# A change to a kernel

A Trainium2 kernel in Tile. Each change is traced through the code before it is run; then its result is given, and at the end why.

## The reference

~~~python
import jax, jax.numpy as jnp
from jax import lax
import numpy as np
D_MODEL = 4096
BATCH = 1
SEQ = 256
DEPTH = 1
N_BRANCHES = 2
POOL_WIDTH = D_MODEL // 2
CONV_WIDTH = D_MODEL // 2
POOL_WINDOWS = (2, 4, 8, 16)
N_POOL_GROUPS = len(POOL_WINDOWS)
POOL_GROUP_DIM = POOL_WIDTH // N_POOL_GROUPS
CONV_K = 3
NORM_EPS = 1e-6
SPLIT_SIZES = (POOL_WIDTH, POOL_WIDTH, CONV_WIDTH, CONV_WIDTH, CONV_WIDTH, CONV_WIDTH,
               N_BRANCHES * D_MODEL)
PROJ_WIDTH = sum(SPLIT_SIZES)
SPLIT_POINTS = tuple(int(v) for v in np.cumsum(SPLIT_SIZES)[:-1])
kernel_name = "hybrid_pool_shortconv_gated_merge"
def rmsnorm(x, w):
    xf = x.astype(jnp.float32)
    y = xf * lax.rsqrt(jnp.mean(xf * xf, axis=-1, keepdims=True) + NORM_EPS)
    return (y * w.astype(jnp.float32)).astype(x.dtype)
def causal_multiscale_pool(u, pool_w, pool_scale):
    b, s, _ = u.shape
    ug = u.reshape(b, s, N_POOL_GROUPS, POOL_GROUP_DIM).astype(jnp.float32)
    cs = lax.cumsum(ug, axis=1)
    cs_pad = jnp.concatenate([jnp.zeros((b, 1, N_POOL_GROUPS, POOL_GROUP_DIM), jnp.float32), cs], axis=1)
    t1 = jnp.arange(1, s + 1, dtype=jnp.float32)
    pooled = []
    for g, w in enumerate(POOL_WINDOWS):
        upper = cs_pad[:, 1:, g]
        lower = jnp.concatenate([jnp.zeros((b, w - 1, POOL_GROUP_DIM), jnp.float32),
                                 cs_pad[:, : s + 1 - w, g]], axis=1)
        count = jnp.minimum(t1, jnp.float32(w))[None, :, None]
        pooled.append((upper - lower) / count - ug[:, :, g])
    pooled = jnp.stack(pooled, axis=2).astype(u.dtype)
    mixed = jnp.einsum('bsgc,gcd->bsgd', pooled, pool_w)
    return mixed.reshape(b, s, POOL_WIDTH) * pool_scale
def causal_gated_shortconv(u, b_gate, c_gate, conv_w, conv_b):
    s = u.shape[1]
    v = c_gate * u
    vpad = jnp.pad(v, ((0, 0), (CONV_K - 1, 0), (0, 0)))
    y = conv_b + sum(conv_w[k] * vpad[:, k:k + s] for k in range(CONV_K))
    return b_gate * y
def setup_inputs(seed: int = 0) -> dict:
    key = jax.random.key(seed)
    ks = jax.random.split(key, 11)
    d = D_MODEL
    x = jax.random.normal(ks[0], (BATCH, SEQ, d), jnp.float32)
    norm_w = 1.0 + 0.02 * jax.random.normal(ks[1], (DEPTH, d), jnp.float32)
    w_in = jax.random.normal(ks[2], (DEPTH, d, PROJ_WIDTH), jnp.float32) * d ** -0.5
    pool_w = jax.random.normal(ks[3], (DEPTH, N_POOL_GROUPS, POOL_GROUP_DIM, POOL_GROUP_DIM), jnp.float32) * POOL_GROUP_DIM ** -0.5
    pool_scale = 1.0 + 0.1 * jax.random.normal(ks[4], (DEPTH, POOL_WIDTH), jnp.float32)
    conv_w = jax.random.normal(ks[5], (DEPTH, CONV_K, CONV_WIDTH), jnp.float32) * CONV_K ** -0.5
    conv_b = 0.02 * jax.random.normal(ks[6], (DEPTH, CONV_WIDTH), jnp.float32)
    gate_b = 0.02 * jax.random.normal(ks[7], (DEPTH, N_BRANCHES, d), jnp.float32)
    w_branch = jax.random.normal(ks[8], (DEPTH, N_BRANCHES, POOL_WIDTH, d), jnp.float32) * POOL_WIDTH ** -0.5
    w_out = jax.random.normal(ks[9], (DEPTH, d, d), jnp.float32) * d ** -0.5
    final_norm_w = 1.0 + 0.02 * jax.random.normal(ks[10], (d,), jnp.float32)
    return {"x": x, "norm_w": norm_w, "w_in": w_in, "pool_w": pool_w,
            "pool_scale": pool_scale, "conv_w": conv_w, "conv_b": conv_b,
            "gate_b": gate_b, "w_branch": w_branch, "w_out": w_out,
            "final_norm_w": final_norm_w}
def reference(x, norm_w, w_in, pool_w, pool_scale, conv_w, conv_b, gate_b, w_branch, w_out, final_norm_w):
    b, s, d = x.shape
    for l in range(DEPTH):
        h = rmsnorm(x, norm_w[l])
        proj = jnp.einsum('bsd,de->bse', h, w_in[l])
        u_p, z_p, u_c, b_c, c_c, z_c, g_logit = jnp.split(proj, SPLIT_POINTS, axis=-1)
        y_pool = causal_multiscale_pool(u_p, pool_w[l], pool_scale[l]) * jax.nn.silu(z_p)
        y_conv = causal_gated_shortconv(u_c, b_c, c_c, conv_w[l], conv_b[l]) * jax.nn.silu(z_c)
        ys = jnp.stack([y_pool, y_conv], axis=2)
        br = jnp.einsum('bsnc,ncd->bsnd', ys, w_branch[l])
        gates = jax.nn.sigmoid(g_logit.reshape(b, s, N_BRANCHES, d) + gate_b[l])
        merged = jnp.sum(gates * br, axis=2)
        x = x + jnp.einsum('bsd,de->bse', merged, w_out[l])
    return rmsnorm(x, final_norm_w)
_drawn_inputs = setup_inputs
def setup_inputs(seed=0):
    import zlib
    import numpy as np
    out = dict(_drawn_inputs(seed))
    spreads = {}
    factors = {'norm_w': 3.857, 'conv_b': 40.237, 'gate_b': 8.0, 'final_norm_w': 8.125, 'pool_scale': 8.0}
    for name, (base, spread) in spreads.items():
        noise = np.random.default_rng([zlib.crc32(name.encode()), seed]).standard_normal(out[name].shape)
        drawn = base * np.exp(spread * noise) if base else spread * noise
        out[name] = __import__('jax').numpy.asarray(drawn.astype(out[name].dtype))
    for name, factor in factors.items():
        out[name] = (out[name] * factor).astype(out[name].dtype)
    return out
~~~

## The kernel

This version passes the check below. Parts that the changes do not touch are left out, as marked.

~~~python
from collections import deque
from contextlib import ExitStack
import concourse.bass as bass
import concourse.tile as tile
from concourse import mybir
from concourse.masks import make_identity
from concourse._compat import with_exitstack
F32 = mybir.dt.float32
F32R = mybir.dt.float32r
BF16 = mybir.dt.bfloat16
AF = mybir.ActivationFunctionType
ALU = mybir.AluOpType
P = 128
T = 256
D = 4096
HALF = D // 2
NU = 1024
NH = 512
EPS = 1e-6
WINDOWS = (2, 4, 8, 16)
KB = 256
NP_X, NS_X = 10, 6
NP_Y, NS_Y = 6, 2
RING = 60
NRAW = 3
AHEAD = 3
TICK = 6
WARM = 10
TAIL = 3
@with_exitstack
def hybrid_block(ctx: ExitStack, tc: tile.TileContext, x, norm_w, w_in, pool_w, pool_scale,
# ... lines 32 to 36 left out
    def act(dst, src, func=AF.Copy, **kw):
        return pin(nc.scalar.activation(dst, src, func, **kw))
    def tt(dst, a, b, op):
        return pin(nc.vector.tensor_tensor(out=dst, in0=a, in1=b, op=op))
    def mul(dst, a, b):
        return tt(dst, a, b, ALU.mult)
    def add(dst, a, b):
        return tt(dst, a, b, ALU.add)
    def sub(dst, a, b):
        return tt(dst, a, b, ALU.subtract)
    def stt(dst, a, s, b, op0, op1, **kw):
        return pin(nc.vector.scalar_tensor_tensor(out=dst, in0=a, scalar=s, in1=b, op0=op0, op1=op1, **kw))
    def load(dst, src):
        return pin(nc.sync.dma_start(dst, src))
    def move(dst, src):
        return pin(nc.gpsimd.dma_start(dst, src))
    const = ctx.enter_context(tc.tile_pool(name="const", bufs=1))
    PSUM = bass.MemoryType.PSUM
    psum = ctx.enter_context(tc.tile_pool(name="psum", bufs=1, space=PSUM))
    dram = ctx.enter_context(tc.tile_pool(name="dram", bufs=1, space=bass.MemoryType.DRAM))
    def sb(name, shape, dt=F32):
        return const.tile(shape, dt, name=name)
# ... lines 59 to 61 left out
    R = sb("R", [P, 2, NU])
    E = sb("E", [P, 2, NU])
    Y = sb("Y", [P, 2, NU])
    V = sb("V", [P, 2, NH])
# ... lines 66 to 73 left out
    PE0 = psum.tile([P, 2, NH], F32, name="sums0")
    PE1 = [psum.tile([P, NH], F32, name=f"sums1{n}") for n in range(2)]
    PF = [psum.tile([P, NH], F32, name=f"shared{i}") for i in range(4)]
    gates_d = dram.tile([2, 4, P, 2, NU], F32, name="gates_d")
    y_d = dram.tile([2, 2, P, 4, 2, T], F32, name="y_d")
    m_d = dram.tile([4, P, 4, 2, T], F32, name="m_d")
    z_d = dram.tile([2, P, 2, NU], F32, name="z_d")
    o_d = dram.tile([3, P, 2, NU], F32, name="o_d")
    xrows = xf.rearrange("(t p) d -> p t d", p=P)
    xhome = (R, E, Y, R)
    def xs(a, b, t=None):
        q = xhome[a // NU]
        s = slice(a % NU, (b - 1) % NU + 1)
        return q[:, :, s] if t is None else q[:, t, s]
    def load_x(a, b, queue=None):
        pin((queue or nc.sync).dma_start(xs(a, b), xrows[:, :, a:b]))
    opening = ExitStack()
    ctx.enter_context(opening)
    op = opening.enter_context(tc.tile_pool(name="opening", bufs=1))
# ... lines 93 to 95 left out
    def p_slot(i):
        return arena[:, 4 * KB * i:4 * KB * (i + 1)].rearrange("p (a k t c) -> p a k t c", a=2, k=2, t=2)
    def s_slot(i):
        o = 4 * KB * NP_X + 7 * KB * i
        return arena[:, o:o + 7 * KB].rearrange("p (a o c) -> p a o c", a=2, o=7)
    def sp_slot(i):
        o = 4 * KB * NP_X + 7 * KB * i
        return arena[:, o:o + 4 * KB].rearrange("p (a k t c) -> p a k t c", a=2, k=2, t=2)
    Q3, Q5, Q6, Q7, A12, A22, A11, A21 = range(8)
    class Operand:
        def __init__(self, kind, view, region):
            self.kind, self.view, self.region = kind, view, region
            self.ready = False
    busy = {}
    class Ring:
        def __init__(self, size):
            self.size, self.head, self.live = size, 0, []
        def alloc(self, n):
            at = self.head if self.head + n <= self.size else 0
            for a, m, _ in self.live:
                if at < a + m and a < at + n:
                    return None
            if at == 0 and self.head + n > self.size and any(a >= self.head for a, _, _ in self.live):
                return None
            block = [at, n, False]
            self.live.append(block)
            self.head = at + n
            return block
        def release(self, block):
            block[2] = True
            while self.live and self.live[0][2]:
                self.live.pop(0)
    rg = Ring(RING)
    def piece(block, off, n):
        o = (block[0] + off) * KB
        return ring[:, o:o + n * KB]
    class Step:
        def __init__(self, unit, kind, src=None, op=None, **kw):
            self.unit, self.kind, self.src, self.op = unit, kind, src, op
            self.__dict__.update(kw)
            self.raw = None
            self.pre = []
        def micros(self):
            r = None if self.src is None else self.raw
            def both(block):
                self.h = piece(block, 0, 8).rearrange("p (k n) -> p k n", k=2)
                self.l = piece(block, 8, 8).rearrange("p (k n) -> p k n", k=2)
                self.block = block
                q = r.rearrange("p (k n) -> p k n", k=2)
                if self is steps[0]:
                    for k in range(2):
                        act(self.h[:, k], q[:, k])
                        sub(self.l[:, k], q[:, k], self.h[:, k].bitcast(F32))
                else:
                    act(self.h, q)
                    sub(self.l, q, self.h.bitcast(F32))
            if self.kind in "PN":
                return self.pre + [(16, None, both)]
            if self.kind == "S":
                q = r.rearrange("p (i n) -> p i n", i=4)
                tv = V
                def sums(_):
                    add(tv, q[:, 0:1].to_broadcast([P, 2, NH]), q[:, 1:3])
                def direct(block):
                    self.bd = block
                    self.dh = piece(block, 0, 6).rearrange("p (i n) -> p i n", i=3)
                    self.dl = piece(block, 6, 6).rearrange("p (i n) -> p i n", i=3)
                    act(self.dh, q[:, 1:4])
                    add(q[:, 0], tv[:, 0], q[:, 2])
                    sub(self.dl, q[:, 1:4], self.dh.bitcast(F32))
                    add(q[:, 1], q[:, 0], q[:, 3])
                def t13(block):
                    self.b13 = block
                    self.h13 = piece(block, 0, 4).rearrange("p (i n) -> p i n", i=2)
                    self.l13 = piece(block, 4, 4).rearrange("p (i n) -> p i n", i=2)
                    act(self.h13, tv)
                    sub(self.l13, tv, self.h13.bitcast(F32))
                def t24(block):
                    self.b24 = block
                    self.h24 = piece(block, 0, 4).rearrange("p (i n) -> p i n", i=2)
                    self.l24 = piece(block, 4, 4).rearrange("p (i n) -> p i n", i=2)
                    act(self.h24, q[:, 0:2])
                    sub(self.l24, q[:, 0:2], self.h24.bitcast(F32))
                return self.pre + [(0, None, sums), (12, None, direct), (8, None, t13), (8, None, t24)]
            if self.kind == "B":
                def parts(block):
                    self.block = block
                    self.h = piece(block, 0, 8).rearrange("p (t n) -> p t n", t=2)
                    self.l = piece(block, 8, 8).rearrange("p (t n) -> p t n", t=2)
                    act(self.h, R)
                    sub(self.l, R, self.h.bitcast(F32))
                return [(16, lambda: self.unit.flags.get("base"), parts)]
            if self.kind == "M":
                g = self.g
                e = E.rearrange("p a n -> p (a n)")[:, g * 1024:(g + 1) * 1024].rearrange(
                    "p (k t) -> p k t", k=4)
                def weights(block):
                    self.bw = block
                    self.h = piece(block, 0, 8).rearrange("p (k n) -> p k n", k=4)
                    self.l = piece(block, 8, 8).rearrange("p (k n) -> p k n", k=4)
                    q = r.rearrange("p (k n) -> p k n", k=4)
                    act(self.h, q)
                    sub(self.l, q, self.h.bitcast(F32))
                def pooled(block):
                    self.ba = block
                    self.ah = piece(block, 0, 4).rearrange("p (k t) -> p k t", k=4)
                    self.al = piece(block, 4, 4).rearrange("p (k t) -> p k t", k=4)
                    act(self.ah, e)
                    sub(self.al, e, self.ah.bitcast(F32))
                return [(16, None, weights), (8, lambda: self.unit.flags.get(f"pooled{g}"), pooled)]
        def groups(self):
            gs = []
            if self is steps[0]:
                for k in range(2):
                    for i in range(3):
                        for t in range(2):
                            for n in range(2):
                                cs = slice(n * NH, (n + 1) * NH)
                                ah, al = self.op.standing(k, t)
                                h, l = self.h[:, k, cs], self.l[:, k, cs]
                                gs.append([("E", t, n), [((ah, h), (al, h), (ah, l))[i]], None])
                gs[-1][2] = [self.block]
            elif self.kind in "PN":
                for t in self.toks:
                    for n in self.halves:
                        cs = slice(n * NH, (n + 1) * NH)
                        mm = {"E": [], "F": []}
                        for k in range(2):
                            ah, al = self.op.standing(k, t)
                            h, l = self.h[:, k, cs], self.l[:, k, cs]
                            mm["F" if self.kind == "N" and k == 0 else "E"] += [(ah, h), (ah, l), (al, h)]
                        gs += [[(b, t, n), mm[b], None] for b in "FE" if mm[b]]
                if self.final:
                    gs[-1][2] = [self.block]
            elif self.kind == "S":
                prods = {"M1": (A11, self.dh, self.dl, 0, ("F", 0, 0)),
                         "N3": (Q3, self.dh, self.dl, 1, ("E", 0, 0)),
                         "M2": (A12, self.dh, self.dl, 2, ("E", 0, 1)),
                         "N5": (Q5, self.h13, self.l13, 0, ("F", 0, 1)),
                         "N7": (Q7, self.h13, self.l13, 1, ("F", 1, 0)),
                         "N6": (Q6, self.h24, self.l24, 0, ("F", 1, 1)),
                         "N4": (A22, self.h24, self.l24, 1, ("E", 1, 1))}
                order = ("N3", "M2", "N4", "M1", "N5", "N7", "N6") if self.closing else (
                    "M1", "N3", "M2", "N5", "N7", "N6", "N4")
                v = self.op.view
                left = {id(self.bd): [self.bd, 3], id(self.b13): [self.b13, 2], id(self.b24): [self.b24, 2]}
                which = {"M1": self.bd, "N3": self.bd, "M2": self.bd, "N5": self.b13, "N7": self.b13,
                         "N6": self.b24, "N4": self.b24}
                for nm in order:
                    o, h, l, i, bank = prods[nm]
                    mm = [(v[:, 0, o], h[:, i]), (v[:, 0, o], l[:, i]), (v[:, 1, o], h[:, i])]
                    e = left[id(which[nm])]
                    e[1] -= 1
                    gs.append([bank, mm, [e[0]] if e[1] == 0 else None])
            return gs
    class Unit:
        def __init__(self, name, src, seq, ops, epi, scaled=False, before=None, dst=None):
            self.name, self.scaled, self.before, self.epi, self.dst = name, scaled, before, epi, dst or R
            self.flags = {}
            self.steps = []
            for kind, i in seq:
                if kind in "PSN":
                    self.steps.append(Step(self, kind, src(i).rearrange("(k p) n -> p k n", p=P), ops[i],
                                           toks=(0, 1), halves=(0, 1), final=True, closing=False))
                elif kind == "B":
                    self.steps.append(Step(self, "B", band=i))
                elif kind == "M":
                    self.steps.append(Step(self, "M", pw[i].rearrange("(k p) n -> p k n", p=P), g=i % 2))
            self.s = any(st.kind == "S" for st in self.steps)
            self.n = any(st.kind == "N" for st in self.steps)
            main = [st for st in self.steps if st.kind in "PSN"]
            if main[-1].kind == "S":
                main[-1].closing = True
            self.total, self.seen = {}, {}
            for st in main:
                if st.kind in "PN":
                    for t in range(2):
                        for n in range(2):
                            for k in "FE":
                                b = (k, t, n)
                                more = (6 if k == "E" else 0) if st.kind == "P" else 3
                                self.total[b] = self.total.get(b, 0) + more
                else:
                    for b in (("F", 0, 0), ("E", 0, 0), ("E", 0, 1), ("F", 0, 1), ("F", 1, 0), ("F", 1, 1),
                              ("E", 1, 1)):
                        self.total[b] = self.total.get(b, 0) + 3
        def closed(self, *banks):
            return all(self.seen.get(b, 0) == self.total.get(b, 0) for b in banks)
    SHARED = [("F", t, n) for t in range(2) for n in range(2)]
    def bank_of(b):
        kind, t, n = b
        return PF[2 * t + n] if kind == "F" else PE1[n] if t else PE0[:, n]
    def shared(i):
        return PF[i]
    def evacuate(u, t):
        dst = E if u.s or u.n else u.dst
        kw = dict(scale=rin[:, t:t + 1]) if u.scaled else {}
        if t == 0:
            act(dst[:, t], PE0.rearrange("p n c -> p (n c)"), **kw)
        else:
            for n in range(2):
                act(dst[:, t, n * NH:(n + 1) * NH], PE1[n], **kw)
    def join(u):
        u.flags["joined"] = True
        def q(t, n):
            return u.dst[:, t, n * NH:(n + 1) * NH]
        act(q(0, 1), shared(0))
        add(q(1, 0), q(0, 1), shared(3))
        add(q(1, 1), q(1, 0), shared(2))
        sub(q(0, 0), shared(1), q(1, 0))
        sub(q(1, 0), q(0, 0), shared(2))
    def combine(u):
# ... lines 308 to 316 left out
        u.flags["base"] = True
    def transposes(src, done):
        items = []
        for j in range(4):
            def f(j=j):
                for i in range(2):
                    for t in range(2):
                        c = (2 * j + i) * P
                        pin(nc.tensor.transpose(shared(j)[:, i * T + t * P:i * T + (t + 1) * P],
                                                src[:, t, c:c + P], ident))
                done(j)
            items.append(f)
        return items
    def pairs(items):
        return [lambda a=a, b=b: (a(), b()) for a, b in zip(items[::2], items[1::2])]
    def put(dst, src):
        for k in range(2):
            move(dst[:, :, 1 - k], src.rearrange("p (q k) t -> p q k t", k=2)[:, :, k])
    def chan(tile_):
        return tile_.rearrange("p a n -> p (a n)").rearrange("p (b t) -> p b t", t=T)
    def bankview(j):
        return shared(j).rearrange("p (b t) -> p b t", t=T)
    def gap(n):
        return [None] * n
    def sigmoid_mul():
        return gap(4) + [lambda: act(E, R, AF.Sigmoid)] + gap(1) + [lambda: mul(R, R, E)]
    units = []
    def make_ops(np_, ns_, p_regions, s_regions):
        ops = []
        for i in range(np_):
            r = p_regions[i]
            v = p_slot(r[1]) if r[0] == "p" else sp_slot(r[1])
            ops.append(Operand("P", v, r))
        for i in range(ns_):
            ops.append(Operand("S", s_slot(s_regions[i][1]), s_regions[i]))
        return ops
    def standing_p(o):
        return lambda k, t: (o.view[:, 0, 1 - k, t], o.view[:, 1, 1 - k, t])
# ... lines 355 to 362 left out
        o.standing = standing_p(o)
    def sequence(np_, ns_):
        ps, ss = list(range(np_)), list(range(np_, np_ + ns_))
        seq = [("P", ps.pop(0)) for _ in range(np_ - max(ns_ - 1, 0) if ns_ else np_)]
        while ss:
            seq.append(("S", ss.pop(0)))
            if ps:
                seq.append(("P", ps.pop(0)))
        return seq
    def spread_sequence(np_, ns_):
        ps, ss = list(range(np_)), list(range(np_, np_ + ns_))
        n = np_ + ns_
        at = {2 + (n - 3) * i // ns_ for i in range(ns_)}
        return [("S", ss.pop(0)) if i in at else ("P", ps.pop(0)) for i in range(n)]
# ... lines 377 to 380 left out
    def in_unit(name, col, epi, seq=None, **kw):
        def src(i):
            return win[2 * i * P:(2 * i + 2) * P, col:col + NU]
        units.append(Unit(name, src, seq or seq_x, x_ops, epi, scaled=True, **kw))
        return units[-1]
    def conv_units(c, first=False):
        base = 2 * HALF + c * NU
        def c_epi(u):
# ... lines 389 to 404 left out
        def gate(j):
            y = chan(Y)[:, 2 * j:2 * j + 2]
            mul(y, bankview(j), y)
        def z_epi(u):
            return sigmoid_mul() + [lambda: move(z_d[c], R)]
        def b_epi(u):
            return [lambda: move(E, z_d[c])] + gap(6) + [lambda: mul(R, R, E)] + gap(4) + transposes(R, gate) + [
                lambda: put(y_d[1, c], chan(Y))]
        in_unit(f"cu{c}", base, lambda u: [], seq=seq_0 if first else None, dst=Y)
        in_unit(f"cc{c}", base + 2 * HALF, c_epi)
        in_unit(f"cz{c}", base + 3 * HALF, z_epi)
        in_unit(f"cb{c}", base + HALF, b_epi)
    def pool_units(c):
        def z_epi(u):
            return sigmoid_mul() + [
                lambda: move(E[:, 0], pool_scale[0, None, c * NU:(c + 1) * NU].to_broadcast([P, NU]))
            ] + gap(5) + [lambda: mul(Y, R, E[:, 0:1].to_broadcast([P, 2, NU]))]
        in_unit(f"pz{c}", HALF + c * NU, z_epi)
        in_unit(f"pu{c}", c * NU, lambda u: [])
        return units[-1]
    def make_bands(c):
        if c == 0:
            pool = bands_open.enter_context(tc.tile_pool(name="bands", bufs=1))
            band_pool.update(cnt=pool.tile([P, 2], F32, name="cnt"),
                             bands=pool.tile([P, 2, T], F32R, name="bands"),
                             edge=pool.tile([P, 2, P], F32R, name="edge"),
                             ic=pool.tile([P, 16], F32, name="ic"))
# ... lines 432 to 452 left out
            pin(nc.vector.tensor_copy(bands[:, g, P:T], fb[:, P:T]))
    def band_sums(st):
        c = st.band
        for b in range(8):
            g = b // 4
            o = shared(b // 2)[:, (b % 2) * T:(b % 2 + 1) * T]
            cs = slice(b * P, (b + 1) * P)
            bands, edge = band_pool["bands"], band_pool["edge"]
            pin(nc.tensor.matmul(o, st.h[:, 0, cs], bands[:, g], start=True, stop=False))
            pin(nc.tensor.matmul(o, st.l[:, 0, cs], bands[:, g], start=False, stop=False))
            pin(nc.tensor.matmul(o[:, P:T], st.h[:, 1, cs], edge[:, g], start=False, stop=False))
            pin(nc.tensor.matmul(o[:, P:T], st.l[:, 1, cs], edge[:, g], start=False, stop=True))
        rg.release(st.block)
        e = chan(E)
        for i in range(2):
            w = WINDOWS[2 * c + i]
            for j in (2 * i, 2 * i + 1):
                act(e[:, 2 * j:2 * j + 2], bankview(j), scale=1.0 / w)
                mul(e[:, 2 * j:2 * j + 2, 0:w - 1], bankview(j)[:, :, 0:w - 1],
                    band_pool["ic"][:, None, 0:w - 1].to_broadcast([P, 2, w - 1]))
            st.unit.flags[f"pooled{i}"] = True
    def mix(st):
        g = st.g
        for t in range(2):
            o = shared(2 * g + t)
            ts = slice(t * P, (t + 1) * P)
            for k in range(4):
                for i, (a, b) in enumerate(((st.ah, st.h), (st.ah, st.l), (st.al, st.h))):
                    pin(nc.tensor.matmul(o, a[:, k, ts], b[:, k], start=(k, i) == (0, 0), stop=(k, i) == (3, 2)))
        rg.release(st.bw)
        rg.release(st.ba)
        cs = slice(g * NH, (g + 1) * NH)
        for t in range(2):
            mul(R[:, t, cs], shared(2 * g + t), Y[:, t, cs])
        if g == 1:
            c = st.c
            def copy(j):
                act(chan(E)[:, 2 * j:2 * j + 2], bankview(j))
            queue.extend(gap(3) + transposes(R, copy) + [lambda: put(y_d[0, c], chan(E))])
    def gate_unit(n, c, before=None):
        def start():
            if before:
                before()
            move(Y[:, 0], gate_b[0, n, None, c * NU:(c + 1) * NU].to_broadcast([P, NU]))
        def epi(u):
            return gap(2) + [lambda: add(R, R, Y[:, 0:1].to_broadcast([P, 2, NU]))] + gap(3) + [
                lambda: act(R, R, AF.Sigmoid), lambda: move(gates_d[n, c], R)]
        return in_unit(f"g{n}_{c}", 6 * HALF + n * D + c * NU, epi,
                       seq=seq_even if (n, c) != (0, 0) else None, before=start)
    def branch_unit(n, c):
        def epi(u):
            if n == 0:
                return gap(2) + [lambda: mul(Y, R, Y)]
            items = [lambda: move(E, gates_d[n, c])] + gap(7)
            def copy(j):
                act(chan(Y)[:, 2 * j:2 * j + 2], bankview(j))
            return items + [lambda: mul(R, R, E), None, lambda: add(R, R, Y)] + gap(5) + pairs(
                transposes(R, copy)) + [
                lambda: c < 3 and put(m_d[c], chan(Y)), lambda: merged.update({c: now[0] + (STORED if c < 3 else 0)})]
        def src(i):
            return wbr[n][2 * i * P:(2 * i + 2) * P, c * NU:(c + 1) * NU]
        units.append(Unit(f"b{n}_{c}", src, seq_y, y_ops[n], epi,
                          before=None if n else lambda: move(Y, gates_d[n, c])))
        return units[-1]
    merged = {}
    def out_unit(c):
        cs = slice(c * NU, (c + 1) * NU)
        def start():
            move(Y[:, 0], final_norm_w[None, cs].to_broadcast([P, NU]))
        def epi(u):
            def square():
                for t in range(2):
                    act(E[:, t], R[:, t], AF.Square, accum_out=ossq[:, t, c:c + 1])
            return [lambda: move(E, xrows[:, :, cs])] + gap(10) + [lambda: add(R, R, E)] + gap(3) + [
                square, lambda: mul(R, R, Y[:, 0:1].to_broadcast([P, 2, NU])), lambda: move(o_d[c], R)]
        def src(i):
            return wout[2 * i * P:(2 * i + 2) * P, cs]
        seq = seq_even if c else seq_x
        if c == 3:
            ps, ss = list(range(NP_X)), list(range(NP_X, NP_X + NS_X))
            at = {1 + (len(ps) + NS_X - TAIL - 2) * i // (NS_X - 1) for i in range(NS_X)}
            seq = [("S", ss.pop(0)) if i in at else ("P", ps.pop(0)) for i in range(NP_X + NS_X)]
        units.append(Unit(f"o{c}", src, seq, m_ops, epi, before=start))
        return units[-1]
    def fill_p(o, src):
        act(o.view[:, 0], src)
        sub(o.view[:, 1], src, o.view[:, 0].bitcast(F32))
        o.ready = True
    def sums_s(st):
        sub(st[:, Q5], st[:, A21], st[:, A22])
        sub(st[:, Q6], st[:, Q5], st[:, A11])
        sub(st[:, Q7], st[:, A11], st[:, A21])
        add(st[:, Q3], st[:, A12], st[:, Q6])
    def fill_s(o, st):
        sums_s(st)
        act(o.view[:, 0], st[:, 0:7])
        sub(o.view[:, 1], st[:, 0:7], o.view[:, 0].bitcast(F32))
        o.ready = True
# ... lines 551 to 571 left out
        def __init__(self, o, src, free, ready):
            self.o, self.free, self.ready, self.src = o, free, ready, src
            self.at = self.st = None
        def fetch(self, st):
            self.at, self.st = now[0], st
            move(st[:, 4:8].rearrange("p o c -> p (o c)"), self.src)
        def fill(self):
            if self.o.kind == "P":
                fill_p(self.o, self.st[:, 4:8].rearrange("p (k t) c -> p k t c", k=2))
            else:
                fill_s(self.o, self.st)
    class Direct:
        def __init__(self, o, src, free, ready):
            self.o, self.free, self.ready, self.src = o, free, ready, src
            self.at, self.st = None, None
        def fill(self):
            fill_direct(self.o, self.src)
    fills = deque()
    now = [0]
    LANDING, STORED = 6, 7
    def pop_fill(force=False):
        now[0] += 1
        if fills and fills[0].free():
            f = fills[0]
            if isinstance(f, Direct):
                if f.ready():
                    fills.popleft().fill()
                    return
                assert not force
            elif f.at is not None and (force or now[0] >= f.at + LANDING):
                fills.popleft().fill()
                return
        used = [f.st for f in fills if f.at is not None]
        nxt = next((f for f in fills if f.at is None), None)
        if nxt is None or isinstance(nxt, Direct) or not nxt.ready():
            return
        st = next((q for q in stages if not any(q is u for u in used)), None)
        if st is not None:
            nxt.fetch(st)
    def later(o, src, free, ready):
        fills.append(Fill(o, src, free, ready))
    conv_units(0, first=True)
    conv_units(1)
    with_band = []
    for c in range(2):
        with_band.append(pool_units(c))
    for n_, c_ in [(n_, c_) for c_ in range(4) for n_ in range(2)]:
        gate_unit(n_, c_)
    last_x = units[-1]
    for c in range(4):
        branch_unit(0, c)
        branch_unit(1, c)
    last_y = units[-2], units[-1]
    for c in range(4):
        out_unit(c)
    def insert(u, c, owner):
        main = u.steps
        b = Step(owner, "B", band=c)
        ms = [Step(owner, "M", pw[2 * c + g].rearrange("(k p) n -> p k n", p=P), g=g, c=c) for g in range(2)]
# ... lines 631 to 634 left out
        while ssteps:
            seq.append(ssteps.pop(0))
            if rest:
                seq.append(rest.pop(0))
        seq += rest
        for s in main:
            s.closing = False
        if seq[-1].kind == "S":
            seq[-1].closing = True
        u.steps = seq
    for c in range(2):
        i = units.index(with_band[c])
        insert(units[i + 1], c, units[i])
    steps = [s for u in units for s in u.steps]
    for u in units:
        for s in u.steps:
            s.host = u
    last = units[-1]
    assert all(s.kind == "P" for s in last.steps[-TAIL:])
    tail = last.steps[-TAIL:]
    def uses(o):
        return sum(1 for s in steps if s.op is o)
    for o in x_ops + y_ops[0] + y_ops[1] + m_ops:
        o.left = uses(o)
    def freed(prev):
        return lambda: prev is None or prev.left == 0
    by_region = {o.region: o for o in x_ops}
    rows = op.tile([P, P], F32, name="rows")
    ones = op.tile([P, P], F32, name="ones")
    rbc = op.tile([P, T], F32, name="rbc")
    std = op.tile([P, P], F32, name="std")
    extra = ring[:, (RING - NS_X) * KB:].rearrange("p (j a c) -> p j a c", j=NS_X, a=2) if NS_X else None
    rg.size = RING - NS_X
    warm = op.tile([P, 2 * P], BF16, name="warm")
    pin(nc.vector.memset(warm, 0.0))
    make_identity(nc, ident)
    pin(nc.gpsimd.memset(ones, 1.0))
    def warm_up(n):
        for _ in range(n):
            pin(nc.tensor.matmul(shared(3)[:, 0:2 * P], warm[:, 0:P], warm, start=True, stop=True))
    warm_up(WARM)
    rows_n = op.tile([32, P], F32, name="rows_n")
# ... lines 677 to 679 left out
    def params():
        pin(nc.tensor.transpose(shared(2)[:, 0:32], rows_n, ident[0:32, 0:32]))
        act(par_n, shared(2)[:, 0:32])
    def conv_params():
        pin(nc.tensor.transpose(shared(3)[:, 0:64], rows[0:64, :], ident[0:64, 0:64]))
        act(par, shared(3)[:, 0:64])
# ... lines 686 to 696 left out
    def square(c):
        for t in range(2):
            sl = xs(c * NH, (c + 1) * NH, t)
            junk = sa[:, 4 * t:4 * t + 4].rearrange("p o c -> p (o c)")
            if t == 0:
                act(junk, sl, AF.Square, accum_out=ssq[:, t, c:c + 1])
            else:
                stt(junk, sl, 1.0, sl, ALU.mult, ALU.mult, accum_out=ssq[:, t, c:c + 1])
    def diagonals():
        for t, q in enumerate((rows, std)):
            pin(nc.vector.tensor_scalar(out=q, in0=ident, scalar1=rin[:, t:t + 1], scalar2=None, op0=ALU.mult))
    def spread():
        for t, q in enumerate((rows, std)):
            pin(nc.tensor.matmul(shared(2)[:, t * P:(t + 1) * P], ones, q, start=True, stop=True))
    def spread_out():
        pin(nc.vector.tensor_copy(rbc, shared(2)[:, 0:T]))
        pin(nc.vector.reciprocal(out=std, in_=rbc[:, 0:P]))
    def turn(p):
        b = shared(p % 2 + (2 if p >= NP_X else 0))
        for k in range(2):
            for t in range(2):
                a = (2 * p + k) * P
                pin(nc.tensor.transpose(b[:, k * T + t * P:k * T + (t + 1) * P], xs(a, a + P, t), ident))
        return b.rearrange("p (k t) -> p k t", k=2)
    def col(p, k):
        return par_n[:, 2 * p + k:2 * p + k + 1]
    def x_direct(p):
        o = x_ops[p]
        b = turn(p)
        for k in range(2):
            act(o.view[:, 0, 1 - k], b[:, k].rearrange("p (t c) -> p t c", t=2), scale=col(p, k))
        for k in range(2):
            stt(o.view[:, 1, 1 - k], b[:, k].rearrange("p (t c) -> p t c", t=2), col(p, k),
                o.view[:, 0, 1 - k].bitcast(F32), ALU.mult, ALU.subtract)
        o.ready = True
    def x_stage(j):
        p = NP_X + j
        b = turn(p)
        for k in range(2):
            act(xs(2 * p * P, 2 * (p + 1) * P, k), b[:, k], scale=col(p, k))
    early = (sa, V.rearrange("p i n -> p (i n)").rearrange("p (o c) -> p o c", o=8))
    def x_sums(j):
        p = NP_X + j
        st = early[j % 2]
        a = xs(2 * p * P, 2 * (p + 1) * P)
        for k in range(2):
            o = A11 if k == 0 else A12
            mul(st[:, o:o + 2].rearrange("p t c -> p (t c)"), a[:, k], rbc)
        sums_s(st)
        mul(st[:, Q3], st[:, Q3], std)
    def x_fill(j):
        p = NP_X + j
        o, st = x_ops[p], early[j % 2]
        act(st[:, A12:A12 + 2].rearrange("p t c -> p (t c)"), xs(2 * p * P, 2 * (p + 1) * P)[:, 1])
        act(o.view[:, 0], st[:, 0:7])
        act(extra[:, j, 0], st[:, A21])
        sub(o.view[:, 1], st[:, 0:7], o.view[:, 0].bitcast(F32))
        sub(extra[:, j, 1], st[:, A21], extra[:, j, 0].bitcast(F32))
        o.ready = True
    for j in range(NS_X):
        o = x_ops[NP_X + j]
        o.standing = lambda k, t, o=o, j=j: (
            (extra[:, j, 0], extra[:, j, 1]) if (k, t) == (0, 1) else
            tuple(o.view[:, a, {(0, 0): A11, (1, 0): A12, (1, 1): A22}[k, t]] for a in range(2)))
    def before(i, fn, *args):
        steps[i].pre.append((0, None, lambda _: fn(*args)))
    def norm():
        rstd_of(ssq, rin, "rin")
    squares = {2: (0,), 3: (1,), 4: (5, 4), 5: (2,), 6: (6, 3), 7: (7,)}
    staged = {9: 5, 10: 5, 11: 6, 12: 7, 13: 8, 14: 8, 15: 9}
    for i in range(len(units[0].steps) + 2):
        if i < NP_X:
            before(i, x_direct, i)
        for c in squares.get(i, ()):
            before(i, square, c)
        if i == 4:
# ... lines 773 to 786 left out
        if 10 <= i < 10 + NS_X:
            before(i, x_sums, i - 10)
    loaded = [s for s in steps if s.src is not None]
    for i, s in enumerate(loaded):
        s.load_index = i
    state = dict(limit=0, nl=0, np=0, micros=None, prepared=0, now=0, mm=0)
    queue = deque()
    def issue_load(s):
        i = s.load_index
        r = raw[:, i % NRAW]
        if s.kind == "M":
            load(r.rearrange("p (k n) -> p k n", k=4), s.src)
        elif i == 0:
            for k in range(2):
                load(r.rearrange("p (k n) -> p k n", k=2)[:, k], s.src[:, k])
        else:
            load(r.rearrange("p (k n) -> p k n", k=2), s.src)
        s.raw = r
    def pump():
        while True:
            moved = False
            nl = state["nl"]
            if nl < len(loaded) and (nl < NRAW or loaded[nl - NRAW].prepared):
                issue_load(loaded[nl])
                state["nl"] += 1
                if nl < 3:
                    for a, b in (((T, NH),), ((NH, NU),), ((NU, 2 * NU), (2 * NU, 3 * NU)))[nl]:
                        load_x(a, b)
                moved = True
            i = state["np"]
            if i < len(steps) and i <= state["limit"]:
                s = steps[i]
                if s.src is None or s.raw is not None:
                    if state["micros"] is None:
                        state["micros"] = deque(s.micros())
                    if state["micros"]:
                        size, guard, fn = state["micros"][0]
                        if guard is None or guard():
                            block = rg.alloc(size) if size else True
                            if block is not None:
                                state["micros"].popleft()
                                fn(block)
                                moved = True
                    if not state["micros"]:
                        s.prepared = True
                        state["micros"] = None
                        state["np"] += 1
                        moved = True
            if not moved:
                return
    for s in steps:
        s.prepared = False
    def tick():
        if queue:
            f = queue.popleft()
            if f:
                f()
        pop_fill()
    def multiply(u, st, group):
        b, mm, release = group
        ps = bank_of(b)
        for lhs, rhs in mm:
            n = u.seen.get(b, 0)
            pin(nc.tensor.matmul(ps, lhs, rhs, start=n == 0, stop=n == u.total[b] - 1))
            u.seen[b] = n + 1
        for block in release or ():
            rg.release(block)
        state["mm"] += len(mm)
    def after_group(u, b):
        if b[0] == "E" and u is not last:
            t = b[1]
            if u.closed(("E", t, 0), ("E", t, 1)) and not u.flags.get(f"e{t}"):
                u.flags[f"e{t}"] = True
                evacuate(u, t)
        while state["mm"] >= TICK:
            state["mm"] -= TICK
            tick()
        state["limit"] = state["now"] + min(AHEAD, state["now"] + 1)
        pump()
# ... lines 866 to 876 left out
    def order_of(seq):
        return [i for _, i in seq]
    def queue_fills():
        for n in range(2):
            for i in order_of(seq_y):
                o = y_ops[n][i]
                later(o, y_d[n, i // 4][:, i % 4].rearrange("p k t -> p (k t)"), freed(o.prev), lambda: True)
        for i in order_of(seq_x):
            o = m_ops[i]
            c = i // 4
            if c < 3:
                later(o, m_d[c][:, i % 4].rearrange("p k t -> p (k t)"), freed(o.prev), lambda c=c: c in merged and now[0] >= merged[c])
            else:
                src = chan(Y)[:, 2 * (i % 4):2 * (i % 4) + 2].rearrange("p k (t c) -> p k t c", t=2)
                fills.append(Direct(o, src, freed(o.prev), lambda: 3 in merged))
    def run_step(u, st):
        if st.kind == "B":
            band_sums(st)
            state["mm"] += 10
            after_group(u, ("F", 0, 0))
            return
        if st.kind == "M":
            mix(st)
            state["mm"] += 24
            after_group(u, ("F", 0, 0))
            return
        while not st.op.ready:
            pop_fill(True)
        gs = st.groups()
        for i, g in enumerate(gs):
            multiply(u, st, g)
            if i == len(gs) - 1:
                st.op.left -= 1
            after_group(u, g[0])
    for u in units:
# ... lines 912 to 917 left out
        if u is last_x:
            bands_open.close()
            more = ctx.enter_context(tc.tile_pool(name="more", bufs=1))
            stages.append(more.tile([P, 8, P], F32, name="sb"))
# ... lines 922 to 924 left out
        for st in u.steps:
# ... lines 926 to 944 left out
    def unpark(c):
        i = last_raw + c
        parked[c] = raw[:, i % NRAW].rearrange("p (t n) -> p t n", t=2)
        load(parked[c], o_d[c])
    lead = last.steps[:-TAIL]
    combined = False
    for st in lead:
# ... lines 952 to 975 left out
    def finish_half(t, n):
        cs = slice(n * NH, (n + 1) * NH)
        add(R[:, t, cs], bank_of(("E", t, n)), R[:, t, cs])
        act(V[:, n], R[:, t, cs], AF.Square, accum_out=ossq[:, t, 3 + n:4 + n])
        mul(E[:, t, cs], R[:, t, cs], Y[:, 0, cs])
# ... lines 981 to 1004 left out
_INS = ["x", "norm_w", "w_in", "pool_w", "pool_scale", "conv_w", "conv_b", "gate_b", "w_branch",
        "w_out", "final_norm_w"]
_OUTS = [((1, 256, 4096), "float32")]
def kernel(**inputs):
# ... lines 1009 to 1015 left out
    for name in _INS:
        a = _np.ascontiguousarray(inputs[name])
        arrays[f"in_{name}_dram"] = a
        args.append(nc.dram_tensor(f"in_{name}_dram", a.shape, _mybir.dt.from_np(a.dtype), kind="ExternalInput").ap())
    for i, (shape, dtype) in enumerate(_OUTS):
        dt = _mybir.dt.from_np(_np.dtype(dtype))
        args.append(nc.dram_tensor(f"out_{i}_dram", shape, dt, kind="ExternalOutput").ap())
# ... lines 1023 to 1027 left out
~~~

## The check

Each version is built for the chip and then run in the instruction-level simulator with its race detector on. The run must end, and the outputs must be finite and agree with the reference within bounds. A version can fail by a data race, a semaphore race, a deadlock, NaN or inf, wrong values, a read of memory that it has not written, or a refusal by the build. The simulator fills memory that was never written with NaN and refuses most reads of bytes that still belong to an earlier tile. Tile gives a tile its slot at its first write; tiles of one tag take their slots in the order in which the code first writes them, while other ready work may be reordered; a deadlock over slots is found when the kernel is built.

## Change 1, to the kernel above

~~~diff
--- before.py
+++ after.py
@@ -112,18 +112,24 @@
             self.size, self.head, self.live = size, 0, []
         def alloc(self, n):
             at = self.head if self.head + n <= self.size else 0
-            for a, m, _ in self.live:
+            for a, m, _, _ in self.live:
                 if at < a + m and a < at + n:
                     return None
-            if at == 0 and self.head + n > self.size and any(a >= self.head for a, _, _ in self.live):
+            if at == 0 and self.head + n > self.size and any(a >= self.head for a, *_ in self.live):
                 return None
-            block = [at, n, False]
+            block = [at, n, 0, n]
             self.live.append(block)
             self.head = at + n
             return block
-        def release(self, block):
-            block[2] = True
+        def release(self, block, n):
+            block[2] += n
             while self.live and self.live[0][2]:
+                first = self.live[0]
+                first[0] += first[2]
+                first[1] -= first[2]
+                first[2] = 0
+                if first[1]:
+                    break
                 self.live.pop(0)
     rg = Ring(RING)
     def piece(block, off, n):
@@ -134,23 +140,22 @@
             self.unit, self.kind, self.src, self.op = unit, kind, src, op
             self.__dict__.update(kw)
             self.raw = None
+            self.ending = False
             self.pre = []
         def micros(self):
             r = None if self.src is None else self.raw
-            def both(block):
-                self.h = piece(block, 0, 8).rearrange("p (k n) -> p k n", k=2)
-                self.l = piece(block, 8, 8).rearrange("p (k n) -> p k n", k=2)
-                self.block = block
-                q = r.rearrange("p (k n) -> p k n", k=2)
-                if self is steps[0]:
-                    for k in range(2):
-                        act(self.h[:, k], q[:, k])
-                        sub(self.l[:, k], q[:, k], self.h[:, k].bitcast(F32))
-                else:
-                    act(self.h, q)
-                    sub(self.l, q, self.h.bitcast(F32))
+            def half(n):
+                def f(block):
+                    self.blocks[n] = block
+                    self.h[n] = piece(block, 0, 4).rearrange("p (k n) -> p k n", k=2)
+                    self.l[n] = piece(block, 4, 4).rearrange("p (k n) -> p k n", k=2)
+                    q = r.rearrange("p (k n) -> p k n", k=2)[:, :, n * NH:(n + 1) * NH]
+                    act(self.h[n], q)
+                    sub(self.l[n], q, self.h[n].bitcast(F32))
+                return f
             if self.kind in "PN":
-                return self.pre + [(16, None, both)]
+                self.blocks, self.h, self.l = [None] * 2, [None] * 2, [None] * 2
+                return self.pre + [(8, None, half(0)), (8, None, half(1))]
             if self.kind == "S":
                 q = r.rearrange("p (i n) -> p i n", i=4)
                 tv = V
@@ -158,22 +163,22 @@
                     add(tv, q[:, 0:1].to_broadcast([P, 2, NH]), q[:, 1:3])
                 def direct(block):
                     self.bd = block
-                    self.dh = piece(block, 0, 6).rearrange("p (i n) -> p i n", i=3)
-                    self.dl = piece(block, 6, 6).rearrange("p (i n) -> p i n", i=3)
+                    d = piece(block, 0, 12).rearrange("p (i a n) -> p i a n", i=3, a=2)
+                    self.dh, self.dl = d[:, :, 0], d[:, :, 1]
                     act(self.dh, q[:, 1:4])
                     add(q[:, 0], tv[:, 0], q[:, 2])
                     sub(self.dl, q[:, 1:4], self.dh.bitcast(F32))
                     add(q[:, 1], q[:, 0], q[:, 3])
                 def t13(block):
                     self.b13 = block
-                    self.h13 = piece(block, 0, 4).rearrange("p (i n) -> p i n", i=2)
-                    self.l13 = piece(block, 4, 4).rearrange("p (i n) -> p i n", i=2)
+                    t = piece(block, 0, 8).rearrange("p (i a n) -> p i a n", i=2, a=2)
+                    self.h13, self.l13 = t[:, :, 0], t[:, :, 1]
                     act(self.h13, tv)
                     sub(self.l13, tv, self.h13.bitcast(F32))
                 def t24(block):
                     self.b24 = block
-                    self.h24 = piece(block, 0, 4).rearrange("p (i n) -> p i n", i=2)
-                    self.l24 = piece(block, 4, 4).rearrange("p (i n) -> p i n", i=2)
+                    t = piece(block, 0, 8).rearrange("p (i a n) -> p i a n", i=2, a=2)
+                    self.h24, self.l24 = t[:, :, 0], t[:, :, 1]
                     act(self.h24, q[:, 0:2])
                     sub(self.l24, q[:, 0:2], self.h24.bitcast(F32))
                 return self.pre + [(0, None, sums), (12, None, direct), (8, None, t13), (8, None, t24)]
@@ -206,27 +211,27 @@
         def groups(self):
             gs = []
             if self is steps[0]:
-                for k in range(2):
+                for n in range(2):
                     for i in range(3):
                         for t in range(2):
-                            for n in range(2):
-                                cs = slice(n * NH, (n + 1) * NH)
+                            for k in range(2):
                                 ah, al = self.op.standing(k, t)
-                                h, l = self.h[:, k, cs], self.l[:, k, cs]
+                                h, l = self.h[n][:, k], self.l[n][:, k]
                                 gs.append([("E", t, n), [((ah, h), (al, h), (ah, l))[i]], None])
-                gs[-1][2] = [self.block]
+                    gs[-1][2] = [(self.blocks[n], 8)]
             elif self.kind in "PN":
-                for t in self.toks:
-                    for n in self.halves:
-                        cs = slice(n * NH, (n + 1) * NH)
-                        mm = {"E": [], "F": []}
-                        for k in range(2):
-                            ah, al = self.op.standing(k, t)
-                            h, l = self.h[:, k, cs], self.l[:, k, cs]
-                            mm["F" if self.kind == "N" and k == 0 else "E"] += [(ah, h), (ah, l), (al, h)]
-                        gs += [[(b, t, n), mm[b], None] for b in "FE" if mm[b]]
-                if self.final:
-                    gs[-1][2] = [self.block]
+                order = [(t, n) for n in self.halves for t in self.toks]
+                if self.ending:
+                    order = [(t, n) for t in self.toks for n in self.halves]
+                for t, n in order:
+                    mm = {"E": [], "F": []}
+                    for k in range(2):
+                        ah, al = self.op.standing(k, t)
+                        h, l = self.h[n][:, k], self.l[n][:, k]
+                        mm["F" if self.kind == "N" and k == 0 else "E"] += [(ah, h), (ah, l), (al, h)]
+                    gs += [[(b, t, n), mm[b], None] for b in "FE" if mm[b]]
+                    if self.final and t == self.toks[-1]:
+                        gs[-1][2] = [(self.blocks[n], 8)]
             elif self.kind == "S":
                 prods = {"M1": (A11, self.dh, self.dl, 0, ("F", 0, 0)),
                          "N3": (Q3, self.dh, self.dl, 1, ("E", 0, 0)),
@@ -238,15 +243,12 @@
                 order = ("N3", "M2", "N4", "M1", "N5", "N7", "N6") if self.closing else (
                     "M1", "N3", "M2", "N5", "N7", "N6", "N4")
                 v = self.op.view
-                left = {id(self.bd): [self.bd, 3], id(self.b13): [self.b13, 2], id(self.b24): [self.b24, 2]}
-                which = {"M1": self.bd, "N3": self.bd, "M2": self.bd, "N5": self.b13, "N7": self.b13,
-                         "N6": self.b24, "N4": self.b24}
                 for nm in order:
                     o, h, l, i, bank = prods[nm]
                     mm = [(v[:, 0, o], h[:, i]), (v[:, 0, o], l[:, i]), (v[:, 1, o], h[:, i])]
-                    e = left[id(which[nm])]
-                    e[1] -= 1
-                    gs.append([bank, mm, [e[0]] if e[1] == 0 else None])
+                    block = {"M": self.bd, "N": self.bd}[nm[0]] if nm in ("M1", "N3", "M2") else (
+                        self.b13 if nm in ("N5", "N7") else self.b24)
+                    gs.append([bank, mm, [(block, 4)]])
             return gs
     class Unit:
         def __init__(self, name, src, seq, ops, epi, scaled=False, before=None, dst=None):
@@ -462,7 +464,7 @@
             pin(nc.tensor.matmul(o, st.l[:, 0, cs], bands[:, g], start=False, stop=False))
             pin(nc.tensor.matmul(o[:, P:T], st.h[:, 1, cs], edge[:, g], start=False, stop=False))
             pin(nc.tensor.matmul(o[:, P:T], st.l[:, 1, cs], edge[:, g], start=False, stop=True))
-        rg.release(st.block)
+        rg.release(st.block, 16)
         e = chan(E)
         for i in range(2):
             w = WINDOWS[2 * c + i]
@@ -479,8 +481,8 @@
             for k in range(4):
                 for i, (a, b) in enumerate(((st.ah, st.h), (st.ah, st.l), (st.al, st.h))):
                     pin(nc.tensor.matmul(o, a[:, k, ts], b[:, k], start=(k, i) == (0, 0), stop=(k, i) == (3, 2)))
-        rg.release(st.bw)
-        rg.release(st.ba)
+        rg.release(st.bw, 16)
+        rg.release(st.ba, 8)
         cs = slice(g * NH, (g + 1) * NH)
         for t in range(2):
             mul(R[:, t, cs], shared(2 * g + t), Y[:, t, cs])
@@ -652,6 +654,8 @@
     last = units[-1]
     assert all(s.kind == "P" for s in last.steps[-TAIL:])
     tail = last.steps[-TAIL:]
+    for u in units:
+        u.steps[-1].ending = True
     def uses(o):
         return sum(1 for s in steps if s.op is o)
     for o in x_ops + y_ops[0] + y_ops[1] + m_ops:
@@ -797,8 +801,9 @@
         if s.kind == "M":
             load(r.rearrange("p (k n) -> p k n", k=4), s.src)
         elif i == 0:
-            for k in range(2):
-                load(r.rearrange("p (k n) -> p k n", k=2)[:, k], s.src[:, k])
+            for n in range(2):
+                cs = slice(n * NH, (n + 1) * NH)
+                load(r.rearrange("p (k n) -> p k n", k=2)[:, :, cs], s.src[:, :, cs])
         else:
             load(r.rearrange("p (k n) -> p k n", k=2), s.src)
         s.raw = r
@@ -849,8 +854,8 @@
             n = u.seen.get(b, 0)
             pin(nc.tensor.matmul(ps, lhs, rhs, start=n == 0, stop=n == u.total[b] - 1))
             u.seen[b] = n + 1
-        for block in release or ():
-            rg.release(block)
+        for block, n in release or ():
+            rg.release(block, n)
         state["mm"] += len(mm)
     def after_group(u, b):
         if b[0] == "E" and u is not last:
~~~

### Trace

1. Hunks in order.
- `Ring`: blocks become `[at, n, 0, n]`; `release(block, n)` advances `first[0]` and shrinks `first[1]` on the oldest block.
- `Step.micros`: a P/N step takes two 8-unit blocks, one per 512-column half. S blocks are laid out as h,l pairs of 4 units per product operand.
- `groups`: steps[0] runs by half. P/N run halves outermost unless `ending`. S releases `(block, 4)` after every product.
- `band_sums` and `mix`: releases of 16, 16 and 8.
- `ending` is set on each unit's last step.
- First load: split by columns instead of by k.
- `multiply`: unpacks `(block, n)`.
The buffers touched are `ring` and `raw`; the PSUM banks are the same, visited in another order.

2. Do the views move when `release` changes `block[0]`? `piece(block, off, n)` is evaluated inside `half`, `direct`, `t13` and `t24`, directly after `alloc`. At that point `block[0]` is untouched, and later changes do not reach the views. This closes.

3. P/N halves. `half(0)` takes 8 units: h in 0..3 as (k=2, n=512), since 4*KB = 1024 columns, and l in 4..7. The raw slice `[:, :, n*NH:(n+1)*NH]` is [P, 2, 512], which matches. With order (0,0),(1,0),(0,1),(1,1), half 0 is released at t=1,n=0 and half 1 at t=1,n=1. With `ending` the order is (0,0),(0,1),(1,0),(1,1), with releases at t=1,n=0 and t=1,n=1. Every read of a half precedes its release, and halves leave in allocation order. Each release is the whole block of 8.

4. steps[0]. For n=0 there are 3*2*2 = 12 groups of one matmul, 6 per bank (E,0,0) and (E,1,0), then the same for n=1. The total per bank is 6 for a P step, as before. The release sits inside the n loop, after the twelfth group. The two loads cover all columns of both k. Both `half` functions read only bytes loaded by then in program order.

5. B and M. B allocates 16 and releases 16. M allocates 16 then 8 and releases `bw` 16 and `ba` 8. Each is whole and comes after the last matmul, so nothing is left over.

6. S layout. `d` is (i=3, a=2, n=512): product operand i occupies units 4i..4i+3 of the block, with 2 units of h and 2 of l. In `t13` and `t24`, i=0 is at 0..3 and i=1 at 4..7. Operands for `act` and `sub` have shape [P, 3, 512] or [P, 2, 512] on both sides, and `h[:, i]` is a unit-step 512-column row. The shapes hold.

7. What does a release of 4 free? `first[0] += first[2]` always frees the lowest remaining units, whichever product has just finished. The order of products must therefore match ascending i. Non-closing order M1, N3, M2, N5, N7, N6, N4 gives i = 0,1,2 in `bd`, 0,1 in `b13`, 0,1 in `b24`. Each release frees precisely the operand just read. That order is sound.

8. Closing order: "N3", "M2", "N4", "M1", "N5", "N7", "N6". Let `bd` start at x.
- N3 reads i=1, units x+4..x+7, and the release of 4 frees x..x+3, which holds M1's h and l.
- M2 reads x+8..x+11, and its release frees x+4..x+7.
- N4 reads i=1 of `b24`, which is not the oldest block, so its `[2]` becomes 4.
- M1 then reads x..x+3, already free for two groups.
The old code kept `bd` until its three products were counted down.

9. Can an allocation land there before M1? After each group `after_group` calls `pump()`, with `limit = now + 3`. Raw slots do not hold preparation back, since a load is issued as soon as `loaded[nl - NRAW].prepared`. The demand is 28 for the S step plus three following P steps of 16 each, 76 in all. The ring holds 60 (54 while `rg.size = RING - NS_X`). Thus 32 units or fewer remain after S, and 8-unit halves fill them with a further half pending. Example: x=0, b13=12, b24=20, halves at 28,36,44,52, head=60. The fifth half gives `at = 0`. After N3 the block is [4,8,..], and 0 < 12 and 4 < 8 overlap, so None. After M2 it is [8,4,..]; 8 < 8 is false, so no overlap, and no live block has a >= 60. The half goes to 0..7.

10. `half` then emits `act(self.h[n], q)` into units 0..3 and `sub` into 4..7. Both come before M1's matmuls in the code. Tile orders by program order, so M1 waits for these writes and multiplies the next step's weights. With x elsewhere and head = x the same happens after M2; with head = x-4 the half covers x-4..x+3 already after N3.

11. A second place in the same order: after N7 `b13` is gone, and the loop meets `b24` with `[2]` = 4 left by N4. That frees `b24`'s first 4 units, N6's operand, before N6 runs.

12. Is `closing` ever true? The constructor sets it if `main[-1].kind == "S"`, and `insert` does likewise. `sequence(10, 6)` gives five P, then S,P,S,P,...,S, so it ends in S; `spread_sequence(10, 6)` puts S at 2,4,6,8,10,12 and ends in P. The assignments of `seq_x`, `seq_y`, `seq_even` and `seq_0` are left out. The separate names and the default `seq_x` point to `sequence` being in use, but no printed line proves it. Following P steps exist in `sequence`, which starts with five P.

13. Hang or refusal? Smaller blocks free sooner, and a shrunk block still leaves through `pop(0)` when `first[1]` is 0. The left-out tail lines may call `release`; they are not judged. The overwritten bytes hold written, finite weights, with ordered accesses, so neither NaN nor a race follows.

14. Weighing: the premature freeing of M1's and N6's operands in closing S steps is the one fault found. It is fixed by build-time order, so every schedule shows it. M1 feeds `shared(0)`, which `join` spreads over all quadrants of the unit. The forecast is finite but wrong values; the main doubt is the unseen sequence assignments.

Verdict before the run: it gives wrong values (chance of passing: 8 in 100).

### Result

The version gave wrong values.

~~~text
output 0 (1, 256, 4096): relative error 6.072e-01 (under 2e-2 is asked for); farthest at (0, 11, 204): -21.830780029296875 for 8.126226425170898
~~~

## Trying a fix

Steps 8 to 11 found it: relative error 6.072e-01, with -21.83 for 8.126 at (0, 11, 204), fits overwritten M1 and N6 operands. In closing order the `[(block, 4)]` release must wait until the block's last product, M1 or N6.

~~~diff
--- before.py
+++ after.py
@@ -249,5 +249,6 @@
                     block = {"M": self.bd, "N": self.bd}[nm[0]] if nm in ("M1", "N3", "M2") else (
                         self.b13 if nm in ("N5", "N7") else self.b24)
-                    gs.append([bank, mm, [(block, 4)]])
+                    n = {"N3": 0, "M2": 0, "M1": 12, "N4": 0, "N6": 8}.get(nm, 4) if self.closing else 4
+                    gs.append([bank, mm, [(block, n)]])
             return gs
     class Unit:
~~~

In closing order `bd` now gives up 12 units after M1 and `b24` gives up 8 after N6, while N5 and N7 still free 4 each in layout order. The totals stay 12, 8 and 8, and a release of 0 changes nothing. Early freeing remains elsewhere. The main risk is a second fault in the left-out tail lines, which may change `toks`, `halves` or `final` and so leave a half unreleased. Chance of passing: 88 in 100.

The patched version passed the check.

The pass confirms that holding `bd` until M1 and `b24` until N6 removes the wrong values; the patched version was not run on a chip. The patch cures the fault, and no further place of it shows in the printed lines. It gives up the early release of these two blocks in closing S steps only. The parts of the patch for `bd` and for `b24` were not run apart, so neither product's share is proven. That N6's operand was overwritten, as the text before the patch has it, is not shown: the printed lines show only that it was freed too early.

## Why change 1 failed

A prefix of a block may be freed only after the last reader of that prefix is issued. The rule comes from the code: `first[0] += first[2]` frees the lowest units, whichever product asked for it. Before the change a countdown held each block until its last product and then freed it whole. The overwrite is in the emitted program, properly ordered, so it does not depend on the timing of a run.

The trace in hindsight. Steps 7 to 11 decided it, and the cause named is the real one. One false phrase, step 10: M1 "multiplies the next step's weights". In step 9's own layout the four halves at 28, 36, 44 and 52 belong to two following P steps, so the half placed at 0..7 belongs to the third. The recounted ring positions, the demand of 76 and the 32 remaining units hold. Step 11's early release is real in the code, and the patched version lacks it, since `b24` is released only after N6. Whether an allocation lands there before N6 depends on the ring's size and on the following steps. In step 9's layout the third P step ends at unit 15 and `limit` lets no further step in, so N6's operand at 20..23 stays intact there. Step 12 rested on left-out lines and a guess about `seq_x`; the result and the repair, which alters closing S steps alone, show that such steps exist. The share of each fault in the error is not run.

To carry over. When a ring allocator changes from whole-block to prefix release, compare every consumption order, special last-step orders included, with the operands' ascending offsets in the block, and look for allocations made between a release and the last read of the units that it frees.
